# A change to a kernel

A Trainium2 kernel in raw Bass. Each change is traced through the code before it is run; then its result is given, and at the end why.

## The inputs

From the reference program:

~~~python
D_MODEL = 1024
BATCH = 1
SEQ = 512
DEPTH = 2
N_A_LAYERS = DEPTH // 2
N_B_LAYERS = DEPTH - N_A_LAYERS
HEAD_DIM = 64
RWKV_HEADS = D_MODEL // HEAD_DIM
DECAY_LORA = 64
AAA_LORA = 64
GATE_LORA = 160
ATTN_HEADS = D_MODEL // HEAD_DIM
KV_HEADS = 4
GROUP = ATTN_HEADS // KV_HEADS
WINDOW = 128
BLOCK = 128
D_FF = 2816
CONV_WIDTH = 3
RMS_EPS = 1e-6
GN_EPS = 64e-5
NEG_INF = -1e30
CHUNK = 64
Q_BLOCK = 128
N_BUCKETS = 32
MAX_DISTANCE = 128
A_HEADS = 4
A_HEAD_DIM = 64
A_V_DIM = 2 * A_HEAD_DIM
A_WIDTH = A_HEADS * A_V_DIM
B_HEADS = 8
B_HEAD_DIM = 64
B_WIDTH = B_HEADS * B_HEAD_DIM
IDX_HEADS = 8
IDX_DIM = 64
TOPK_MAX = 256
BIAS_HEADS = A_HEADS + B_HEADS
L0_WIDTH = A_WIDTH + B_WIDTH
L0_SIZES = (A_HEADS * 2 * A_HEAD_DIM, A_HEADS * 2 * A_HEAD_DIM, A_WIDTH,
            B_WIDTH, B_HEAD_DIM, B_HEAD_DIM,
            IDX_HEADS * IDX_DIM, IDX_DIM, IDX_HEADS,
            L0_WIDTH)
L0_COLS = sum(L0_SIZES)
C_HEADS = 16
C_NOPE = 64
C_ROPE = 32
C_V = 64
def setup_inputs(seed=0):
    out = dict(first_inputs(seed))
    for name, value in second_inputs(seed + 1).items():
        if name != "x":
            out[name + "_2"] = value
    return out
def setup_inputs(seed=0):
    import zlib
    import numpy as np
    out = dict(_drawn_inputs(seed))
    spreads = {}
    factors = {'w_decay1': 8.0,
     'w_decay2': 8.0,
     'sinks': 8.0,
     'conv_b': 3.357,
     'rel_bias_2': 3.871,
     'e_norm_2': 8.0,
     'e_lam_q1_2': 8.0,
     'e_lam_k1_2': 8.0,
     'e_lam_q2_2': 8.0,
     'e_lam_k2_2': 8.0,
     'e_subln_2': 8.0,
     'o_norm_2': 8.0,
     'o_q_norm_2': 8.0,
     'o_kv_norm_2': 8.0,
     'final_norm_2': 2.829}
    for name, (base, spread) in spreads.items():
        noise = np.random.default_rng([zlib.crc32(name.encode()), seed]).standard_normal(out[name].shape)
        drawn = base * np.exp(spread * noise) if base else spread * noise
        out[name] = __import__('jax').numpy.asarray(drawn.astype(out[name].dtype))
    for name, factor in factors.items():
        out[name] = (out[name] * factor).astype(out[name].dtype)
    return out
~~~

## The kernel

This version passes the check below. Parts that the changes do not touch are left out, as marked.

~~~python
from contextlib import ExitStack
import numpy as np
import concourse.bass as bass
from concourse import mybir
F32 = mybir.dt.float32
I32 = mybir.dt.int32
ALU = mybir.AluOpType
ACT = mybir.ActivationFunctionType
AX = mybir.AxisListType
P = 128
T = 512
D = 1024
KT = D // P
DFF = 2816
FT = DFF // P
HD = 64
CH = 64
NC = T // CH
PAIRS = D // (2 * HD)
QB = T // P
TOPK = min(256, T // 4)
# ... lines 22 to 74 left out
    at, n = {}, 0
    for name, a in parts.items():
        at[name] = (n, a.shape[1])
        n += a.shape[1]
    return at, np.concatenate([np.asarray(a, np.float32) for a in parts.values()], 1)
# ... lines 80 to 101 left out
LO, HI = slice(0, T // 2), slice(T // 2, T)
class Steps:
    def __init__(self, sem, names):
        self.sem, self.names, self.next = sem, names, 0
        self.index = {n: i for i, n in enumerate(names)}
        assert len(self.index) == len(names)
    def at(self, turn, name):
        return turn * len(self.names) + (self.index[name] + 1)
    def done(self, instruction, name):
        assert self.names[self.next % len(self.names)] == name, (self.names[self.next % len(self.names)], name)
        self.next += 1
        instruction.then_inc(self.sem, 1)
class Counts:
    def __init__(self, sem, turns):
        self.sem, self.next = sem, 0
        self.steps = [(turn, n) for turn, names in enumerate(turns) for n in names]
        self.value = {x: i + 1 for i, x in enumerate(self.steps)}
    def at(self, turn, name):
        return self.value[turn, name]
    def done(self, instruction, name):
        assert self.steps[self.next][1] == name, (self.steps[self.next], name)
        self.next += 1
        instruction.then_inc(self.sem, 1)
class Turns:
    def __init__(self, sem, names, before=0):
        self.sem, self.names, self.before, self.next = sem, names, before, 0
    def at(self, layer, i, s, name):
        n = len(self.names)
        return i * (2 * n) + ((layer * SEVENS + s + self.before) * n + self.names.index(name) + 1)
    def done(self, instruction, name):
        assert self.names[self.next % len(self.names)] == name, name
        self.next += 1
        instruction.then_inc(self.sem, 1)
class Kernel:
    def __init__(self, nc, ctx, ins, out):
        self.nc, self.ins, self.out, self.ctx = nc, ins, out, ctx
        self.arena = ctx.enter_context(nc.sbuf_tensor("arena", [P, ARENA], F32))
        self.ps = ctx.enter_context(nc.psum_tensor("banks", [P, 8, T], F32))
# ... lines 140 to 145 left out
    def sem(self, name):
        return self.ctx.enter_context(self.nc.semaphore(name))
    def at(self, off, *shape):
        n = int(np.prod(shape))
        assert off + n <= ARENA, (off, shape)
        v = self.arena[:, off:off + n]
        return v if len(shape) == 1 else v.rearrange(
            "p (a b) -> p a b", a=shape[0]) if len(shape) == 2 else v.rearrange(
            "p (a b c) -> p a b c", a=shape[0], b=shape[1])
# ... lines 155 to 157 left out
    def der(self, col, n=1):
        return self.arena[:, DER0 + col:DER0 + col + n] if isinstance(col, int) \
            else self.arena[:, bass.ds(col + DER0, n)]
# ... lines 161 to 210 left out
class TimeMix:
# ... lines 212 to 233 left out
        at = k.at
# ... lines 235 to 238 left out
        self.factor, self.var = at(SM0, QB), at(SM0 + QB, QB)
# ... lines 240 to 260 left out
        k, ps, V, S = self.k, self.k.ps, self.start_dve, self.start_pe
# ... lines 262 to 265 left out
        pe.wait_ge(V.sem, V.at(0, "r3"))
# ... lines 267 to 276 left out
        k, ps, V = self.k, self.k.ps, self.start_dve
# ... lines 278 to 292 left out
        k, A, V = self.k, self.start_act, self.start_dve
# ... lines 294 to 301 left out
        ps, S = self.k.ps, self.start_pe
# ... lines 303 to 306 left out
        ps, S = self.k.ps, self.start_pe
# ... lines 308 to 311 left out
        ps, S = self.k.ps, self.start_pe
# ... lines 313 to 315 left out
        k, V, A = self.k, self.start_dve, self.start_act
        def own(name):
            dve.wait_ge(V.sem, V.at(0, name))
# ... lines 319 to 326 left out
        for name, mix, cols in (("mu_w", 1, slice(0, HD)), ("mu_a", 4, slice(HD, P))):
# ... lines 328 to 330 left out
        dve.wait_ge(A.sem, A.at(0, "root"))
        V.done(dve.tensor_scalar(v, k.ps[:, 6, 0:QB], 1.0 / D, RMS_EPS, ALU.mult, ALU.add), "var")
# ... lines 333 to 352 left out
        for name, mix, out in (("k", 2, self.xk), ("g", 5, self.xg), ("r", 0, self.xr), ("v", 3, self.xv)):
# ... lines 354 to 368 left out
    def dense_tensor(self, pe, n, first, end):
        k, ps, A = self.k, self.k.ps, self.early_act
# ... lines 371 to 380 left out
        for j in range(first, end):
# ... lines 382 to 393 left out
            elif j == 8:
# ... lines 395 to 400 left out
                if n >= 2:
                    pe.wait_ge(self.tail_dve.sem, self.tail_dve.at(n - 2, "normed"))
# ... lines 403 to 454 left out
    def turned_tensor(self, pe, n, names):
        source = {"V": "V", "B": "BC", "K": "KC"}
# ... lines 457 to 465 left out
    def opening_tensor(self, pe, n):
        ps, S, V, E, A = self.k.ps, self.level_pe, self.level_dve, self.early_dve, self.early_act
# ... lines 468 to 470 left out
        if n:
            pe.wait_ge(self.scan_dve.sem, self.scan_dve.at(n - 1, "r1"))
# ... lines 473 to 483 left out
        self.turned_tensor(pe, n, ("V", "B"))
# ... lines 485 to 498 left out
    def levels_tensor(self, pe, n, fill):
        ps, S, V, A = self.k.ps, self.level_pe, self.level_dve, self.level_act
# ... lines 501 to 507 left out
        def inverse(lv, g, i):
# ... lines 509 to 546 left out
        ps, S, V, ar, vt = self.k.ps, self.level_pe, self.level_dve, self.ar[n % 2], self.by_chunk(self.t["VT"])
        pe.wait_ge(V.sem, V.at(n, "gram_k1"))
        pe.wait_ge(self.turned_act.sem, self.turned_act.at(n, "V"))
# ... lines 550 to 563 left out
        ps, S, V, A, L = self.k.ps, self.scan_pe, self.scan_dve, self.scan_act, self.level_dve
# ... lines 565 to 570 left out
        def at(c):
            return slice(c * CH, c * CH + CH)
# ... lines 573 to 627 left out
    def out_tensor(self, pe):
# ... lines 629 to 632 left out
        if t == 0:
            if m % 2 == 0:
                pe.wait_ge(k.landed[m // 2], 16 * (TURN["w_o"] + 1))
            if m < 2:
                pe.wait_ge(self.level_dve.sem, self.level_dve.at(PAIRS - 1, f"gram_k{m}"))
            if m == 3:
                pe.wait_ge(self.tail_dve.sem, self.tail_dve.at(PAIRS - 2, "normed"))
        pe.wait_ge(self.tail_dve.sem, self.tail_dve.at(t, "gated"))
        o = (m % 2 * KT + t) * P
        ins = pe.matmul(k.ps[:, self.OUT_BANK[m], :], k.ring[m // 2][:, o:o + P], k.h[:, t, :], start=t == 0, stop=False)
# ... lines 643 to 696 left out
    def early_scalar(self, act, n, names):
        k, ps, t = self.k, self.k.ps, self.t
        A, D_, V, S = self.early_act, self.dense_pe, self.early_dve, self.side_pe
        def since(steps, n, name):
            if n >= 0:
                act.wait_ge(steps.sem, steps.at(n, name))
# ... lines 703 to 748 left out
        w, bank = {"turned": (0, 5), "rhs": (1, 7)}[name]
# ... lines 750 to 755 left out
    def y_scalar(self, act, n):
        A, V = self.tail_act, self.tail_dve
        act.wait_ge(self.scan_pe.sem, self.scan_pe.at(n, "y"))
        if n:
            act.wait_ge(V.sem, V.at(n - 1, "normed"))
        A.done(act.activation(self.t["Y"], self.k.ps[:, 7, :], ACT.Copy), "y")
        A.done(act.activation(self.t["YSQ"], self.k.ps[:, 7, :], ACT.Square), "y_square")
    def y_root_scalar(self, act, n):
        act.wait_ge(self.tail_pe.sem, self.tail_pe.at(n, "var"))
# ... lines 765 to 771 left out
        S, A, c = self.level_pe, self.level_act, slice(4 * g, 4 * g + 4)
# ... lines 773 to 777 left out
        V, A, c = self.level_dve, self.level_act, slice(4 * g, 4 * g + 4)
# ... lines 779 to 829 left out
    def early_vector(self, dve, n, names):
        k, ps, t, A, V, S = self.k, self.k.ps, self.t, self.early_act, self.early_dve, self.side_pe
        by_chunk, ar = self.by_chunk, self.ar[n % 2]
        r, v = self.key_root, self.key_var
        def own(name):
            dve.wait_ge(V.sem, V.at(n, name))
        def ready(name):
            dve.wait_ge(A.sem, A.at(n, name))
        def since(steps, n, name):
            if n >= 0:
                dve.wait_ge(steps.sem, steps.at(n, name))
# ... lines 841 to 894 left out
        k, ps, S, V = self.k, self.k.ps, self.level_pe, self.level_dve
        def own(name):
            dve.wait_ge(V.sem, V.at(n, name))
# ... lines 898 to 905 left out
        V.done(dve.tensor_tensor(self.t[f"BON{n % 2}"], ps[:, 3, :], self.t["V"], ALU.mult), "bonus")
# ... lines 907 to 920 left out
        k, ps, S, V = self.k, self.k.ps, self.level_pe, self.level_dve
# ... lines 922 to 943 left out
        ps, S, V, ar = self.k.ps, self.scan_pe, self.scan_dve, self.ar[n % 2]
# ... lines 945 to 959 left out
        k, ps, t, V = self.k, self.k.ps, self.t, self.tail_dve
        r, v = self.y_root, self.y_var
        def own(name):
            dve.wait_ge(V.sem, V.at(n, name))
# ... lines 964 to 1025 left out
def stream(sp, k, name, first=0, end=None):
    slabs, width = STREAM[name]
    def slab(i, s, source):
        sp.wait_ge(k.used[s], i + TURN[name])
        sp.dma_start(k.ring[s][:, 0:width], source).then_inc(k.landed[s], 16)
    if end is None:
        with sp.Fori(0, slabs // 2) as i:
            for s in range(2):
                slab(i, s, k.ins[name][bass.ds(2 * i + s, 1), :, :].rearrange("a p n -> p (a n)"))
    else:
        for j in range(first, end):
            slab(j // 2, j % 2, k.ins[name][j, :, :])
TILES = {"w_o": 4, "o_attn": 4, "e_in": 26, "e_o": 8, "o_in": 24, "o_o": 8}
BASE = {}
_n = 0
# ... lines 1041 to 1047 stand in the diff
        self.summed, self.copied = k.sem("tile_summed"), k.sem("tile_copied")
    def start(self, act):
        act.drain().then_inc(self.copied, 4)
    def slab(self, pe, name, i, s, source, tiles=2, kt=KT, ready=None):
        k, base = self.k, BASE[name]
        pe.wait_ge(k.landed[s], i * 16 + (TURN[name] + 1) * 16)
        for m in range(tiles):
            j = (s * tiles + m) % 4
            pe.wait_ge(self.copied, i * (2 * tiles) + (base + s * tiles + m + 1))
            for t in range(kt):
                if ready and m == 0:
                    ready(t)
                ins = pe.matmul(k.ps[:, j, :], k.ring[s][:, (m * kt + t) * P:(m * kt + t + 1) * P],
                                source[:, t, :], start=t == 0, stop=t == kt - 1)
# ... lines 1062 to 1073 stand in the diff
                                start=i == 0, stop=i == KT - 1)
                if i == 0 and m == 0:
                    k.begun(ins, 0)
                if i == KT - 1:
                    ins.then_inc(self.summed, 1)
    def tensor_begun(self, pe, mix):
        k, name = self.k, "w_o"
        assert not mix.out_left
        pe.wait_ge(mix.tail_dve.sem, mix.tail_dve.at(PAIRS - 1, "gated"))
# ... lines 1083 to 1090 left out
    def tensor_halves(self, pe, name, source, bridge, n, loaded=None):
# ... lines 1092 to 1115 left out
    def landed_tensor(self, pe, name, n):
        pe.wait_ge(self.k.landed[n % 2], 16 * (TURN[name] + n // 2 + 1))
        return self.k.ring[n % 2], n % 2
    def free_tensor(self, pe, name, j):
        pe.wait_ge(self.copied, BASE[name] + j + 1)
    def tile_tensor(self, pe, name, j, ring, m, slot, ready=None, fill=None):
# ... lines 1122 to 1200 left out
class Down:
    ORDER = [1, 0, 3, 2, 5, 4, 7, 6]
    def __init__(self, k, up):
# ... lines 1204 to 1207 left out
        self.products, self.parts, self.weights, self.joined = (
            Counts(k.sem(f"down_{n}"), 2 * [x, x, x, y]) for n, x, y in zip(("products", "parts", "weights", "joined"), names, last))
# ... lines 1210 to 1216 left out
    def tensor(self, pe, layer, bridge, n):
        k, ps, up = self.k, self.k.ps, self.up
        S, A, W, J = self.products, self.parts, self.weights, self.joined
        name, actv = f"down{layer}", self.actv
        gated, crossed = 2 + layer * FT, layer * FT * 2
        last = FT // 2 - 1
        def product(n, bank, w, x, first, waits=None, after=None):
            for t in range(FT // 2):
                if waits:
                    waits(t)
                ins = pe.matmul(ps[:, bank, LO], w[:, t, :], x[:, t, :], start=first and t == 0, stop=t == last,
                                skip_group_check=not first)
                if after:
                    after(ins, t)
            S.done(ins, n)
# ... lines 1232 to 1234 left out
        for q in range(4):
            turn = 4 * layer + q
            one, two = self.raw(0, 0), self.raw(0, 1)
            def even_ready(t):
                if q == 0 and t in (0, last):
                    pe.wait_ge(up.used, gated + FT - (1 if t else 3))
            def odd_ready(t):
                if q == 0 and t in (0, last):
                    pe.wait_ge(up.used, gated + FT - (0 if t else 2))
# ... lines 1244 to 1288 left out
    def part_scalar(self, act, turn, name):
        product, bank, until = {"p1": ("P1", 0, "c11"), "u2": ("P6", 0, "c12"), "p5": ("P5", 1, "c22"), "u3": ("P7", 0, "c22")}[name]
        S, A, J = self.products, self.parts, self.joined
        act.wait_ge(S.sem, S.at(turn, product))
# ... lines 1293 to 1318 left out
    def weights_vector(self, dve, layer, q):
        k, S, W, turn = self.k, self.products, self.weights, 4 * layer + q
        a11, a12, a21, a22 = (self.raw(row, odd) for row in range(2) for odd in range(2))
        for slot in range(2):
            dve.wait_ge(k.landed[slot], (TURN[f"down{layer}"] + q + 1) * 16)
        for name, x, y, op, own, use in (("S1", a21, a22, ALU.add, None, "P5"), ("S2", self.s["S1"], a11, ALU.subtract, "S1", "P6"),
                                         ("S3", a11, a21, ALU.subtract, None, "P7"),
                                         ("S4", a12, self.s["S2"], ALU.subtract, "S2", "P3")):
# ... lines 1327 to 1332 left out
        ps, S, A, J, o = self.k.ps, self.products, self.parts, self.joined, bridge.o[n]
# ... lines 1334 to 1351 left out
    def late_vector(self, dve, layer, bridge, n, name):
        ps, S, J, o, turn = self.k.ps, self.products, self.joined, bridge.o[n], 4 * layer + 3
        if name == "P5":
            dve.wait_ge(S.sem, S.at(turn, "P5"))
# ... lines 1356 to 1403 left out
class Bridge:
    def __init__(self, k, lin, down):
        self.k, self.lin, self.down = k, lin, down
# ... lines 1407 to 1409 left out
        self.root = k.at(NSQ0 + 4 * T, 32)
# ... lines 1411 to 1436 left out
        bank, blocks = self.banks(n, norm)[0], self.blocks(norm)
# ... lines 1438 to 1445 left out
        bank, blocks = self.banks(n, norm)[1], self.blocks(norm)
# ... lines 1447 to 1465 left out
    def half_tile_scalar(self, act, n, h, i):
        ps, half = self.k.ps, (LO, HI)[h]
        act.wait_ge(self.half_summed, 4 * n + 4 * h + i + 1)
        self.half_scalar(act, n, h, i, ps[:, i, half])
        act.activation(self.o[n][:, 4 + i, half], ps[:, i, half], ACT.Copy).then_inc(self.half_copied, 1)
# ... lines 1471 to 1479 left out
        k, lin, D_ = self.k, self.lin, self.dve
# ... lines 1481 to 1528 left out
    def own(self, dve, n, name):
        dve.wait_ge(self.dve.sem, self.dve.at(0, f"{n}.{name}"))
    def inverse_vector(self, dve, n, norm):
        (r, v), b = self.factors(norm), self.blocks(norm)
        dve.wait_ge(self.act.sem, self.act.at(0, f"{n}.root{norm}"))
# ... lines 1534 to 1572 left out
        k, lin = self.k, self.lin
# ... lines 1574 to 1623 left out
class ConvUp:
    def __init__(self, k):
        self.k = k
        self.products = Turns(k.sem("up_products"), ["P1", "P5", "P6", "P3", "P7", "P2", "P4"])
# ... lines 1628 to 1637 left out
        self.summed, self.last_tap, self.taps, self.gelu, self.used = (
            k.sem(n) for n in ("up_summed", "up_last_tap", "up_taps", "up_gelu", "up_gated"))
# ... lines 1640 to 1647 left out
    def slab(self, pe, layer, pair, source, ready=None):
        k, name, base, s = self.k, f"up{layer}", layer * FT, pair % 2
        pe.wait_ge(k.landed[s], (TURN[name] + pair // 2 + 1) * 16)
# ... lines 1651 to 1661 left out
    def tensor(self, pe, layer, bridge, n):
# ... lines 1663 to 1665 left out
        self.slab(pe, layer, 2, k.h, ready=lambda t: bridge.wait_normed(pe, n, t))
# ... lines 1667 to 1675 left out
    def seven_tensor(self, pe, layer, i, s, first=False):
        k, ps, S, A, J, W = self.k, self.k.ps, self.products, self.parts, self.joined, self.weights
        a11, a12, _, a22 = self.raw(s)
        y, xa, xb = ps[:, UP + 2 * s, LO], ps[:, UP + 2 * s + 1, LO], ps[:, UP + 2 * s + 1, HI]
        def product(name, out, w, x, start):
            for q in range(4):
                ins = pe.matmul(out, w[:, q, :], x[:, q, :], start=start and q == 0, stop=q == 3, skip_group_check=not start)
                if name == "P1" and q == 0:
                    k.begun(ins, s)
            S.done(ins, name)
# ... lines 1686 to 1725 left out
    def part_scalar(self, act, layer, i, s, name):
        A, S = self.parts, self.products
        product, bank = {"p1": ("P1", 0), "p5": ("P5", 1), "u2": ("P6", 0), "u3": ("P7", 0), "c21": ("P4", 0)}[name]
        act.wait_ge(S.sem, S.at(layer, i, s, product))
# ... lines 1730 to 1734 left out
        J, A = self.joined, self.parts
# ... lines 1736 to 1821 left out
    def turned_vector(self, dve, layer, bridge, n):
        h = self.k.h
        b11, b12, b21, b22 = (h[:, odd::2, half] for odd in range(2) for half in (LO, HI))
        bridge.own(dve, n, f"h{KT - 1}")
        dve.wait_ge(self.summed, 2 * PLAIN * layer + 4)
        t1, t2, t3, t4 = self.t
        dve.tensor_tensor(t1, b12, b11, ALU.subtract).then_inc(self.turned, 1)
        dve.wait_ge(self.turned, 4 * layer + 1)
        dve.tensor_tensor(t2, b22, t1, ALU.subtract).then_inc(self.turned, 1)
        dve.tensor_tensor(t3, b22, b12, ALU.subtract).then_inc(self.turned, 1)
        dve.wait_ge(self.turned, 4 * layer + 2)
        dve.tensor_tensor(t4, b21, t2, ALU.subtract).then_inc(self.turned, 1)
    def cross_vector(self, dve, layer, q):
# ... lines 1835 to 1837 left out
        t2, t3, t4 = (tile(a, q) for a in self.cross)
        count = q * 4 + layer * FT * 2
        dve.wait_ge(self.used, q * 2 + (2 + layer * FT + 2))
        dve.tensor_tensor(t3, odd[:, HI], even[:, HI], ALU.subtract).then_inc(self.crossed, 1)
        dve.tensor_tensor(even[:, HI], even[:, HI], even[:, LO], ALU.subtract).then_inc(self.crossed, 1)
        dve.wait_ge(self.crossed, count + 2)
        dve.tensor_tensor(t2, odd[:, HI], even[:, HI], ALU.subtract).then_inc(self.crossed, 1)
        dve.wait_ge(self.crossed, count + 3)
        dve.tensor_tensor(t4, odd[:, LO], t2, ALU.subtract).then_inc(self.crossed, 1)
    def weights_vector(self, dve, layer, i, s, first=False):
        k, S, W = self.k, self.products, self.weights
        a11, a12, a21, a22 = self.raw(s % 2)
        dve.wait_ge(k.landed[s % 2], i * 16 + (TURN[f"up{layer}"] + (PLAIN + s) // 2 + 1) * 16)
        for name, x, y, op, own, use in (("S1", a21, a22, ALU.add, None, "P5"), ("S2", self.s["S1"], a11, ALU.subtract, "S1", "P6"),
                                         ("S4", a12, self.s["S2"], ALU.subtract, "S2", "P3"),
                                         ("S3", a11, a21, ALU.subtract, None, "P7")):
# ... lines 1854 to 1859 left out
        ps, S, A, J, p = self.k.ps, self.products, self.parts, self.joined, self.part
        bank = UP + 2 * s + 1
# ... lines 1862 to 1920 left out
class Attend:
# ... lines 1922 to 1925 left out
        self.scored, self.turned, self.summed = (Steps(k.sem(f"{name}_{e}"), ["x"]) for e in ("scored", "turned", "summed"))
# ... lines 1927 to 1974 left out
        for g, bank, heads in self.units(c):
# ... lines 1976 to 2006 left out
    def tensor(self, pe, ready, project, free, more=None):
# ... lines 2008 to 2018 left out
        for g, bank, heads in self.units(c):
# ... lines 2020 to 2044 left out
    def masks_vector(self, dve, c, sinks=None):
        part, n, b = self.couples[c]
        scale = -(96 ** -0.5) if part.latent else -1.0
        for w in range(2):
            raw = self.raw(c, w)
            wide = raw.shape[1]
            source = self.k.ps[:, w, 0:wide]
# ... lines 2052 to 2060 left out
            if second is not None:
                self.added.done(dve.tensor_tensor(raw, source, first, ALU.add), "x")
                dve.wait_ge(self.added.sem, self.added.at(self.add[c] + w, "x"))
                source, first = raw, second
# ... lines 2065 to 2088 left out
class Queries:
    def __init__(self, k, name, turn, pairs):
        self.k, self.turn, self.pairs = k, turn, pairs
        self.summed, self.copied = Steps(k.sem(f"{name}_queries_summed"), ["x"]), Steps(k.sem(f"{name}_queries_copied"), ["x"])
# ... lines 2093 to 2111 left out
    def ready_tensor(self, pe, n):
        pe.wait_ge(self.copied.sem, self.copied.at(n, "x"))
# ... lines 2114 to 2121 left out
class Window:
# ... lines 2123 to 2175 left out
    def kv_scalar(self, act, bridge):
# ... lines 2177 to 2185 left out
        for b in range(QB):
            act.activation(self.vt[:, b, :], k.ps[:, 2 + b // 2, (b % 2) * 256:(b % 2) * 256 + 256], ACT.Copy,
                           scale=r[:, b:b + 1]).then_inc(self.kv_act, 1)
    def tensor(self, pe, bridge, lin):
        Q, A = self.queries, self.attend
        def free(c, n):
            if n:
                pe.wait_ge(self.out.sem, self.out.at(n - 1, "x"))
        def between(s):
# ... lines 2195 to 2201 stand in the diff
        A.tensor(pe, lambda s, n: Q.ready_tensor(pe, n), between, free)
        between(None)
    def scalar(self, act):
        Q, A = self.queries, self.attend
        def more(s):
            Q.step_scalar(act, s, A)
# ... lines 2208 to 2217 left out
class Sevens:
# ... lines 2219 to 2222 left out
    def __init__(self, k, lin):
        self.k, self.lin = k, lin
# ... lines 2225 to 2229 left out
        self.products = Steps(k.sem("seven_products"), ["P1", "P5", "P6", "P3", "P7", "P2", "P4"])
# ... lines 2231 to 2234 left out
        self.turned = Steps(k.sem("seven_turned"), ["t1", "t2", "t3", "t4"])
        self.grouped = Steps(k.sem("seven_grouped"), [f"{t}_{i}" for i in range(4) for t in ("t1", "t2", "t3", "t4")])
        self.gates = [n for n in self.stage if n.endswith("in")]
        self.streams = [n for n in self.stage if n.endswith("_o")]
# ... lines 2239 to 2248 left out
    def input_blocks(x):
        return [x[:, odd::2, half] for odd in range(2) for half in (LO, HI)]
    def weight_blocks(self, slab):
        ring = self.k.ring[slab % 2][:, 0:16 * P].rearrange("p (m t c) -> p m t c", m=2, t=KT)
        return [ring[:, m, odd::2, :] for m in range(2) for odd in range(2)]
# ... lines 2254 to 2260 stand in the diff
        _, slot = lin.landed_tensor(pe, name, slab)
        lin.free_tensor(pe, name, j + 1)
        a11, a12, _, a22 = self.weight_blocks(slab)
        b11, _, b21, b22 = self.input_blocks(x)
        (t1, t2, t3, t4), s = self.t(name), self.s(name)
        y, xa, xb = self.sums(j)
# ... lines 2267 to 2278 stand in the diff
        pe.wait_ge(A.sem, A.at(n, "p1"))
        pe.wait_ge(W.sem, W.at(n, "S2"))
        pe.wait_ge(V.sem, V.at(stage, "t2" if whole else "t2_3"))
        product("P6", y, s["S2"], t2, False)
        pe.wait_ge(A.sem, A.at(n, "p5"))
        pe.wait_ge(W.sem, W.at(n, "S4"))
        product("P3", xa, s["S4"], b22, False)
        pe.wait_ge(A.sem, A.at(n, "u2"))
        pe.wait_ge(W.sem, W.at(n, "S3"))
        pe.wait_ge(V.sem, V.at(stage, "t3" if whole else "t3_3"))
# ... lines 2289 to 2291 left out
        pe.wait_ge(V.sem, V.at(stage, "t4" if whole else "t4_3"))
        product("P4", y, a22, t4, False)
    def part_scalar(self, act, name, p, j, part):
        product, bank = {"p1": ("P1", 0), "p5": ("P5", 1), "u2": ("P6", 0), "u3": ("P7", 0)}[part]
        act.wait_ge(self.products.sem, self.products.at(self.first[name] + p, product))
        self.parts.done(act.activation(self.part(name, p)[part], self.k.ps[:, j % 4 + bank, LO], ACT.Copy), part)
    def gate_scalar(self, act, name, p, j, dst, step):
        J, n = self.joined, self.turn_of(self.gates, name, p)
        if step == "c21":
            act.wait_ge(self.products.sem, self.products.at(self.first[name] + p, "P4"))
# ... lines 2302 to 2308 left out
    def turned_vector(self, dve, name, x):
        b11, b12, b21, b22 = self.input_blocks(x)
        t1, t2, t3, t4 = self.t(name)
        V, n = self.turned, self.gates.index(name)
        V.done(dve.tensor_tensor(t1, b12, b11, ALU.subtract), "t1")
        dve.wait_ge(V.sem, V.at(n, "t1"))
        V.done(dve.tensor_tensor(t2, b22, t1, ALU.subtract), "t2")
        V.done(dve.tensor_tensor(t3, b22, b12, ALU.subtract), "t3")
# ... lines 2317 to 2340 stand in the diff
        S, W, n, s = self.products, self.weights, self.first[name] + p, self.s(name)
        a11, a12, a21, a22 = self.weight_blocks(slab)
        x, y, op, own, use = {"S1": (a21, a22, ALU.add, None, "P5"), "S2": (s["S1"], a11, ALU.subtract, "S1", "P6"),
                              "S4": (a12, s["S2"], ALU.subtract, "S2", "P3"), "S3": (a11, a21, ALU.subtract, None, "P7")}[which]
        if which == "S1":
            dve.wait_ge(self.k.landed[slab % 2], 16 * (TURN[name] + slab // 2 + 1))
# ... lines 2347 to 2390 left out
class Second:
    def __init__(self, k, lin, bridge):
# ... lines 2393 to 2410 left out
        self.lat_act = Steps(k.sem("latent_norm_squared"), [f"square{t}" for t in range(5)] + ["root"])
        self.lat_dve = Steps(k.sem("latent_norm_inverse"), ["add1", "add2", "add4", "var0", "var1", "inverse", "r0", "r1", "r2", "r3",
# ... lines 2413 to 2416 left out
        self.even = Attend(k, "even", [
            Part("diff", 4, lambda n, w, b: self.queries.q[n % 2][w * HD:w * HD + HD, b * P:b * P + P],
                 lambda n, w, k0, k1: self.kg[w * HD:w * HD + HD, n, k0:k1],
                 lambda n, w, kb: self.va[:, kb, n * P:n * P + P], lambda n, w, b, wide: (self.bias[:, n, T - wide:T], None)),
            Part("sparse", 4, lambda n, w, b: self.queries.q[n % 2][w * HD:w * HD + HD, b * P:b * P + P],
                 lambda n, w, k0, k1: self.kg[w * HD:w * HD + HD, 4, k0:k1], lambda n, w, kb: self.vw[:, kb, 0:HD],
# ... lines 2423 to 2431 stand in the diff
        self.odd = Attend(k, "odd", [Part(
            "latent", PAIRS, lambda n, w, b: self.qt[n % 2 * 2 + w][:, b * P:b * P + P],
            lambda n, w, k0, k1: self.kt[n % 2 * 2 + w][:, k0:k1],
# ... lines 2435 to 2494 left out
    def even_in_scalar(self, act):
        lin, name = self.lin, "e_in"
        act.wait_ge(lin.copied, 4 + BASE[name] + 4)
        for b in range(QB):
            act.wait_ge(lin.summed, BASE[name] + 4 + b + 1)
            act.activation(self.vw[:, b, :], self.k.ps[:, b, 0:72], ACT.Copy)
            act.activation(self.va[:, b, 0:VALUES - 72], self.k.ps[:, b, 72:VALUES], ACT.Copy).then_inc(lin.copied, 1)
# ... lines 2502 to 2559 left out
    def setup_tensor(self, pe):
# ... lines 2561 to 2565 left out
        pe.matmul(k.ps[:, 5, 0:2], self.ones, k.der(44, 2), start=True, stop=True).then_inc(self.setup_pe, 1)
    def setup_scalar(self, act):
# ... lines 2568 to 2573 left out
        act.activation(k.der(40, 2), k.ps[:, 5, 0:2], ACT.Exp).then_inc(self.setup_act, 1)
# ... lines 2575 to 2583 left out
    def setup_vector(self, dve):
        k = self.k
        dve.tensor_tensor(k.der(44, 2), k.vec("lam", 0, 2), k.vec("lam", 2, 2), ALU.mult).then_inc(self.setup_dve, 1)
        dve.tensor_scalar(k.der(43), k.vec("subln"), 1.0 - LAM_INIT, None, ALU.mult)
        dve.wait_ge(self.setup_act, 2)
        dve.tensor_tensor(k.der(42), k.der(41), k.der(40), ALU.subtract).then_inc(self.setup_dve, 1)
# ... lines 2590 to 2596 left out
    def choose_vector(self, dve, part, parts):
        steps = [(i, b) for i in range(TOPK // 8) for b in range(1, QB)]
# ... lines 2599 to 2612 left out
        if part == parts - 1:
            dve.wait_ge(self.taken, len(steps) + 1)
            for b in range(1, QB):
                wide = self.idx[:, b, 0:(b + 1) * P]
                dve.tensor_scalar(wide, wide, 0.5 * TAKEN, MASKED, ALU.is_gt, ALU.mult)
    def even_tensor(self, pe):
        k, Q, A = self.k, self.queries, self.even
        def free(c, n):
# ... lines 2621 to 2626 stand in the diff
            n = s // 4 - 1
            if s % 4 == 3 and 0 <= n < 4:
                pe.wait_ge(self.norm_act.sem, self.norm_act.at(0, f"square{n}"))
# ... lines 2630 to 2634 left out
            if s % 2 == 0 and 0 <= n < 4:
                pe.wait_ge(self.norm_dve.sem, self.norm_dve.at(0, f"normed{n - 1}" if n else "r3"))
                r = self.factors()[0]
                for b in range(QB):
                    ins = pe.matmul(k.ps[:, 5, b * P:b * P + P], r[:, n * QB + b:n * QB + b + 1].broadcast_to([P, P]),
                                    self.ident, start=True, stop=True)
# ... lines 2641 to 2657 stand in the diff
    def even_scalar(self, act):
        k, Q, A = self.k, self.queries, self.even
        def more(s):
# ... lines 2661 to 2668 stand in the diff
            if s == 20:
                act.wait_ge(self.norm_pe.sem, self.norm_pe.at(0, "sum3"))
                self.norm_act.done(act.activation(self.factors()[0], k.ps[:, 5, 0:16], ACT.Sqrt, bias=k.eps, scale=1.0 / P), "root")
        Q.scalar(act, 0, A)
        A.scalar(act, more)
    def even_vector(self, dve):
        k, A, V = self.k, self.even, self.norm_dve
        def own(name):
            dve.wait_ge(V.sem, V.at(0, name))
        def step(ins, j):
            V.done(ins, f"r{j}")
            own(f"r{j}")
        def more(s):
# ... lines 2682 to 2687 stand in the diff
            if s == 21:
                r, v = self.factors()
                dve.wait_ge(self.norm_act.sem, self.norm_act.at(0, "root"))
                V.done(dve.tensor_scalar(v, k.ps[:, 5, 0:16], 1.0 / P, RMS_EPS, ALU.mult, ALU.add), "var")
                V.done(dve.reciprocal(r, r), "inverse")
                own("inverse")
                refined(dve, v, r, step)
# ... lines 2695 to 2710 stand in the diff
        k, lin, name = self.k, self.lin, "o_in"
        lin.tensor_after(pe, name, self.bridge, 4)
        ring, slot = lin.landed_tensor(pe, name, 2)
        for j in (4, 5):
            lin.tile_tensor(pe, name, j, ring, j % 2, slot,
                            ready=(lambda t: self.bridge.wait_normed(pe, 4, t)) if j == 4 else None)
# ... lines 2717 to 2723 left out
        pe.wait_ge(self.lat_dve.sem, self.lat_dve.at(0, "normed"))
# ... lines 2725 to 2741 left out
    def latent_spread_tensor(self, pe):
        k, V = self.k, self.lat_dve
        r, _ = self.factors()
        pe.wait_ge(V.sem, V.at(0, "r3"))
# ... lines 2746 to 2779 left out
    def odd_in_vector(self, dve):
        k, lin, bridge, name, V = self.k, self.lin, self.bridge, "o_in", self.lat_dve
        def own(step):
            dve.wait_ge(V.sem, V.at(0, step))
# ... lines 2784 to 2808 left out
        dve.wait_ge(self.lat_act.sem, self.lat_act.at(0, "root"))
# ... lines 2810 to 2827 left out
    def rope_vector(self, dve):
# ... lines 2829 to 2831 left out
        dve.tensor_tensor(self.rot[0][rows], self.kg[other, 5, :], trig[other], ALU.mult).then_inc(self.rope_dve, 1)
        dve.tensor_tensor(self.rot[1][rows], self.kg[rows, 5, :], trig[rows], ALU.mult).then_inc(self.rope_dve, 1)
# ... lines 2834 to 2861 left out
    def latent_tensor(self, pe):
        A = self.odd
        def ready(s, n):
            pe.wait_ge(self.odd_act.sem, self.odd_act.at(n, "k1"))
            pe.wait_ge(self.odd_dve.sem, self.odd_dve.at(n, "q1"))
        def project(s):
            n, what = (s + 5) // 4, (s + 5) % 4
            if n < PAIRS and what < 3:
                self.project_tensor(pe, n, ("q0", "q1", "k")[what])
# ... lines 2871 to 2877 stand in the diff
        for what in ("q0", "q1", "k"):
            self.project_tensor(pe, 0, what)
# ... lines 2880 to 2885 stand in the diff
            eng.wait_ge(self.odd.scored.sem, self.odd.scored.at(8 * (n - 2) + 7, "x"))
    def pair_scalar(self, act, n, what):
        k, S = self.k, self.odd_pe
# ... lines 2889 to 2911 left out
    def latent_vector(self, dve):
        A = self.odd
        def more(s):
# ... lines 2915 to 2921 left out
            if s == 26:
                dve.wait_ge(self.odd_pe.sem, self.odd_pe.at(PAIRS - 1, "k"))
                dve.wait_ge(self.odd_out.sem, self.odd_out.at(5, "x"))
# ... lines 2925 to 2949 left out
    def vector(self, dve):
# ... lines 2951 to 2958 left out
        dve.wait_ge(self.odd_out.sem, self.odd_out.at(PAIRS - 1, "x"))
# ... lines 2960 to 2963 left out
def program(nc, ins, out):
    with ExitStack() as ctx:
        k = Kernel(nc, ctx, ins, out)
        mix, lin, up, win = TimeMix(k), Linear(k), ConvUp(k), Window(k)
# ... lines 2968 to 2979 left out
        def _(sp):
# ... lines 2981 to 2987 left out
            sp.dma_start(k.arena[:, CONST0 + first:CONST0 + CR.shape[1]], ins["consts_rwkv"][:, first:]).then_inc(mix.masks_loaded, 16)
            stream(sp, k, "w_mix")
            stream(sp, k, "w_o", 0, 3)
            sp.wait_ge(mix.tail_dve.sem, mix.tail_dve.at(PAIRS - 1, "gated"))
# ... lines 2992 to 3067 left out
def laid_out(i):
# ... lines 3069 to 3086 left out
    mix = []
# ... lines 3088 to 3141 left out
~~~

## The check

Each version is built for the chip and then run in the instruction-level simulator with its race detector on. The run must end, and the outputs must be finite and agree with the reference within bounds. A version can fail by a data race, a semaphore race, a deadlock, NaN or inf, wrong values, a read of memory that it has not written, or a refusal by the build. The simulator fills memory that was never written with NaN and refuses most reads of bytes that still belong to an earlier tile.

## Change 1, to the kernel above

~~~diff
--- before.py
+++ after.py
@@ -1041,7 +1041,7 @@
 for _name, _tiles in TILES.items():
     BASE[_name] = _n
     _n += _tiles
-EARLY_PARTS = {28: (0,), 29: (1,), 30: (2,), 31: (3,), 32: (4, 5), 33: (6,), None: (7,)}
+EARLY_PARTS = {27: (0,), 28: (1,), 29: (2,), 30: (3,), 31: (4,), 32: (5,), 33: (6,), None: (7,)}
 class Linear:
     def __init__(self, k):
         self.k = k
@@ -1062,12 +1062,13 @@
                 if m == 0 and t == 0:
                     k.begun(ins, s)
             ins.then_inc(self.summed, 1)
-    def early_tensor(self, pe, name, s, order, source, ready):
+    def early_tensor(self, pe, name, s, order, source, ready, free):
         k = self.k
         for i in EARLY_PARTS.get(s, ()):
             t = order[i]
             if i == 0:
                 pe.wait_ge(k.landed[0], 16 * (TURN[name] + 1))
+                free()
             ready(t)
             for m in range(2):
                 ins = pe.matmul(k.ps[:, 6 + m, :], k.ring[0][:, (m * KT + t) * P:(m * KT + t + 1) * P], source[:, t, :],
@@ -2195,7 +2196,7 @@
             if s is not None:
                 Q.step_tensor(pe, s)
             lin.early_tensor(pe, "o_attn", s, range(KT), self.k.at(MIX0, KT, T),
-                             lambda t: pe.wait_ge(self.out.sem, self.out.at(t, "x")))
+                             lambda t: pe.wait_ge(self.out.sem, self.out.at(t, "x")), lambda: Q.ready_tensor(pe, PAIRS - 1))
         bridge.wait_normed(pe, 1, KT - 1)
         Q.tensor(pe, 0, Q.AHEAD)
         pe.wait_ge(self.kv_act, QB)
@@ -2254,7 +2255,15 @@
     def sums(self, j):
         ps = self.k.ps
         return ps[:, j % 4, LO], ps[:, j % 4 + 1, LO], ps[:, j % 4 + 1, HI]
+    def open_tensor(self, pe, name, j, slab, x):
+        self.lin.landed_tensor(pe, name, slab)
+        self.lin.free_tensor(pe, name, j + 1)
+        w, b11 = self.weight_blocks(slab)[0], self.input_blocks(x)[0]
+        for q in range(4):
+            ins = pe.matmul(self.sums(j)[0], w[:, q, :], b11[:, q, :], start=q == 0, stop=q == 3)
+        self.products.done(ins, "P1")
     def tensor(self, pe, name, p, j, slab, x):
+        opened = name in self.streams and p == 0
         k, lin, S, A, W, n = self.k, self.lin, self.products, self.parts, self.weights, self.first[name] + p
         whole = name in self.gates
         V, stage = (self.turned, self.gates.index(name)) if whole else (self.grouped, self.streams.index(name))
@@ -2267,12 +2276,13 @@
         def product(name, out, w, x, start):
             for q in range(4):
                 ins = pe.matmul(out, w[:, q, :], x[:, q, :], start=start and q == 0, stop=q == 3, skip_group_check=not start)
-                if name == "P1" and q == 0:
+                if name == ("P5" if opened else "P1") and q == 0:
                     k.begun(ins, slot)
                 if name == "P4" and q == 2:
                     ins.then_inc(lin.summed, 2)
             S.done(ins, name)
-        product("P1", y, a11, b11, True)
+        if not opened:
+            product("P1", y, a11, b11, True)
         pe.wait_ge(W.sem, W.at(n, "S1"))
         pe.wait_ge(V.sem, V.at(stage, "t1" if whole else "t1_3"))
         product("P5", xa, s["S1"], t1, True)
@@ -2317,24 +2327,26 @@
         dve.wait_ge(V.sem, V.at(n, "t2"))
         V.done(dve.tensor_tensor(t4, b21, t2, ALU.subtract), "t4")
     GROUPS = {"e_o": (0, 2, 1, 3), "o_o": (0, 1, 2, 3)}
-    def group_vector(self, dve, name, i, x):
+    def group_vector(self, dve, name, i, x, steps=(0, 1)):
         q = self.GROUPS[name][i]
         b11, b12, b21, b22 = (b[:, q, :] for b in self.input_blocks(x))
         t1, t2, t3, t4 = (t[:, q, :] for t in self.t(name))
         V, n = self.grouped, self.streams.index(name)
-        V.done(dve.tensor_tensor(t1, b12, b11, ALU.subtract), f"t1_{i}")
-        dve.wait_ge(V.sem, V.at(n, f"t1_{i}"))
-        V.done(dve.tensor_tensor(t2, b22, t1, ALU.subtract), f"t2_{i}")
-        V.done(dve.tensor_tensor(t3, b22, b12, ALU.subtract), f"t3_{i}")
-        dve.wait_ge(V.sem, V.at(n, f"t2_{i}"))
-        V.done(dve.tensor_tensor(t4, b21, t2, ALU.subtract), f"t4_{i}")
+        if 0 in steps:
+            V.done(dve.tensor_tensor(t1, b12, b11, ALU.subtract), f"t1_{i}")
+            dve.wait_ge(V.sem, V.at(n, f"t1_{i}"))
+            V.done(dve.tensor_tensor(t2, b22, t1, ALU.subtract), f"t2_{i}")
+        if 1 in steps:
+            V.done(dve.tensor_tensor(t3, b22, b12, ALU.subtract), f"t3_{i}")
+            dve.wait_ge(V.sem, V.at(n, f"t2_{i}"))
+            V.done(dve.tensor_tensor(t4, b21, t2, ALU.subtract), f"t4_{i}")
     def ahead_vector(self, dve, name, s, x):
-        if s in (26, 28, 30):
-            self.group_vector(dve, name, (s - 26) // 2, x)
-        if s == 31:
+        if 26 <= s < 32:
+            self.group_vector(dve, name, (s - 26) // 2, x, (s % 2,))
+        if s == 32:
             self.weight_vector(dve, name, 0, 1, "S1")
             self.weight_vector(dve, name, 0, 1, "S2")
-        if s == 32:
+        if s == 33:
             self.weight_vector(dve, name, 0, 1, "S4")
             self.weight_vector(dve, name, 0, 1, "S3")
     def weight_vector(self, dve, name, p, slab, which):
@@ -2423,9 +2435,9 @@
                  lambda n, w, b, wide: (self.bias[:, 2 * n + 4 + w, T - wide:T], self.idx[:, b, 0:wide]))])
         self.oc, self.osq = k.at(OC0, 4, T), k.at(OSQ0, 2, T)
         self.norm_pe = Steps(k.sem("even_norm_summed"), [f"sum{n}" for n in range(4)] + [f"spread{n}" for n in range(4)])
-        self.norm_act = Steps(k.sem("even_norm_squared"), [f"{e}{n}" for n in range(4) for e in ("copy", "square")] + ["root"])
-        self.norm_dve = Steps(k.sem("even_norm_inverse"), ["var", "inverse", "r0", "r1", "r2", "r3"]
-                              + [f"{e}{n}" for n in range(4) for e in ("normed", "gated")])
+        self.norm_act = Steps(k.sem("even_norm_squared"), [f"square{n}" for n in range(4)] + ["root"])
+        self.norm_dve = Steps(k.sem("even_norm_inverse"), [f"gated{n}" for n in range(4)] + ["var", "inverse", "r0", "r1", "r2", "r3"]
+                              + [f"normed{n}" for n in range(4)])
         self.even_out, self.odd_out = Steps(k.sem("even_out"), ["x"]), Steps(k.sem("odd_out"), ["x"])
         self.qt, self.kt = [k.at(QT0 + i * T, T) for i in range(4)], [k.at(KT0 + i * T, T) for i in range(4)]
         late = k.const(CA_AT, "late")
@@ -2621,6 +2633,7 @@
             pair = c // QB
             if 1 <= pair <= 4:
                 pe.wait_ge(self.norm_act.sem, self.norm_act.at(0, f"square{pair - 1}"))
+                pe.wait_ge(self.norm_dve.sem, self.norm_dve.at(0, f"gated{pair - 1}"))
             elif pair > 4:
                 pe.wait_ge(self.even_out.sem, self.even_out.at(pair - 5, "x"))
         def more(s):
@@ -2641,17 +2654,18 @@
                 self.norm_pe.done(ins, f"spread{n}")
         def ready(t):
             if t < 4:
-                pe.wait_ge(self.norm_dve.sem, self.norm_dve.at(0, f"gated{t}"))
+                pe.wait_ge(self.norm_dve.sem, self.norm_dve.at(0, f"normed{t}"))
             else:
                 pe.wait_ge(self.even_out.sem, self.even_out.at(t - 4, "x"))
         def between(s):
             if s is not None:
                 Q.step_tensor(pe, s)
-            self.lin.early_tensor(pe, "e_o", s, (4, 0, 5, 1, 2, 3, 6, 7), self.mix, ready)
+            self.lin.early_tensor(pe, "e_o", s, (4, 0, 5, 1, 2, 3, 6, 7), self.mix, ready, lambda: Q.ready_tensor(pe, PAIRS - 1))
         pe.wait_ge(self.index_act.sem, self.index_act.at(23, "x"))
         Q.tensor(pe, 0, Q.AHEAD)
         pe.wait_ge(self.lin.copied, 4 + BASE["e_in"] + 26)
         A.tensor(pe, lambda s, n: Q.ready_tensor(pe, s // QB), between, free, more)
+        self.sevens.open_tensor(pe, "e_o", 2, 1, self.mix)
         between(None)
     def factors(self):
         return self.k.at(ST0 + 32, 16), self.k.at(ST0 + 48, 16)
@@ -2661,8 +2675,7 @@
             Q.step_scalar(act, s, A)
             n = s // 4 - 1
             if s % 4 == 1 and 0 <= n < 4:
-                act.wait_ge(A.summed.sem, A.summed.at(4 * n + 3, "x"))
-                self.norm_act.done(act.activation(self.oc[:, n, :], k.ps[:, 4, :], ACT.Copy), f"copy{n}")
+                act.wait_ge(self.norm_dve.sem, self.norm_dve.at(0, f"gated{n}"))
                 if n >= 2:
                     act.wait_ge(self.norm_pe.sem, self.norm_pe.at(0, f"sum{n - 2}"))
                 self.norm_act.done(act.activation(self.osq[:, n % 2, :], k.ps[:, 4, :], ACT.Square), f"square{n}")
@@ -2682,6 +2695,9 @@
             if s < 32 - self.EARLY:
                 self.choose_vector(dve, self.EARLY + s, 32)
             pair = s // 4 - 1
+            if s % 4 == 1 and 0 <= pair < 4:
+                dve.wait_ge(A.summed.sem, A.summed.at(4 * pair + 3, "x"))
+                V.done(dve.tensor_tensor(self.oc[:, pair, :], k.ps[:, 4, :], self.kg[:, pair + 6, :], ALU.mult), f"gated{pair}")
             if s % 4 == 1 and pair >= 4:
                 dve.wait_ge(A.summed.sem, A.summed.at(4 * pair + 3, "x"))
                 self.even_out.done(dve.tensor_tensor(self.mix[:, pair, :], k.ps[:, 4, :], self.kg[:, pair + 6, :], ALU.mult), "x")
@@ -2695,16 +2711,14 @@
             n = (s - 23) // 2
             if s % 2 == 1 and 0 <= n < 4:
                 dve.wait_ge(self.norm_pe.sem, self.norm_pe.at(0, f"spread{n}"))
-                oc = self.oc[:, n, :]
-                V.done(dve.scalar_tensor_tensor(oc, oc, k.der(43), k.ps[:, 5, :], ALU.mult, ALU.mult), f"normed{n}")
-                own(f"normed{n}")
-                V.done(dve.tensor_tensor(self.mix[:, n, :], oc, self.kg[:, n + 6, :], ALU.mult), f"gated{n}")
+                V.done(dve.scalar_tensor_tensor(self.mix[:, n, :], self.oc[:, n, :], k.der(43), k.ps[:, 5, :], ALU.mult, ALU.mult),
+                       f"normed{n}")
             if s == 26:
-                own("gated1")
+                own("normed1")
             if s == 28:
                 dve.wait_ge(self.even_out.sem, self.even_out.at(1, "x"))
             if s == 30:
-                own("gated3")
+                own("normed3")
             self.sevens.ahead_vector(dve, "e_o", s, self.mix)
         A.vector(dve, more, lam=self.lam)
     def odd_in_tensor(self, pe):
@@ -2871,7 +2885,8 @@
             out(s)
         def out(s):
             self.lin.early_tensor(pe, "o_o", s, range(KT), self.mix,
-                                  lambda t: pe.wait_ge(self.odd_out.sem, self.odd_out.at(t, "x")))
+                                  lambda t: pe.wait_ge(self.odd_out.sem, self.odd_out.at(t, "x")),
+                                  lambda: ready(None, PAIRS - 1))
         def free(c, n):
             if n:
                 pe.wait_ge(self.odd_out.sem, self.odd_out.at(n - 1, "x"))
@@ -2880,6 +2895,7 @@
         self.project_tensor(pe, 1, "q0")
         pe.wait_ge(self.lin.copied, 4 + BASE["o_in"] + 24)
         A.tensor(pe, ready, project, free)
+        self.sevens.open_tensor(pe, "o_o", 2, 1, self.mix)
         out(None)
     def free_pair(self, eng, n):
         if n >= 2:
~~~

### Trace

1. The hunks, in order.
- `EARLY_PARTS`: the early matmuls into PSUM banks 6 and 7 start at step 27, one part per step.
- `early_tensor`: new argument `free`, called at `i == 0`.
- `Window.between`: `free` is `Q.ready_tensor(pe, PAIRS - 1)`.
- New `Sevens.open_tensor`: product P1 into bank `j % 4`, half LO, semaphore `products`; `opened` is true for streams at `p == 0`.
- `Sevens.tensor`: P1 is skipped when opened, and `k.begun` moves to P5.
- `group_vector` is split in two halves; `ahead_vector` runs them at steps 26 to 31 and the weights at 32 and 33.
- `norm_act` loses `copy{n}`; `norm_dve` becomes gated0..3, var, inverse, r0..r3, normed0..3.
- `free` in `even_tensor` also waits on `gated{pair - 1}`.
- `ready` waits on `normed{t}`; `open_tensor` for "e_o" precedes `between(None)`.
- `even_scalar`: the Copy of bank 4 and the wait on `A.summed` go, and a wait on `gated{n}` comes.
- `even_vector`: a new `tensor_tensor` from bank 4 and `kg` into `oc`; `normed` writes `mix`; the `own` names change.
- `latent_tensor`: a `free` lambda, and `open_tensor` for "o_o".

2. Does the `norm_dve` name order match the issue order? `gated{pair}` is issued at s = 5, 9, 13, 17 with values 1 to 4. `var` to `r3` come at s = 21 with values 5 to 10, and `normed0..3` at s = 23, 25, 27, 29 with values 11 to 14. `norm_act` runs square0..3 at 5, 9, 13, 17 and root at 20. Both assertions in `done` hold.

3. Are the readers of bank 4 apart? VectorE waits on `A.summed.at(4 * pair + 3, "x")`, value 4 for pair 0 and 16 for pair 3, then reads the bank. ScalarE waits on `gated{n}` before Square, so it follows both the sum and the VectorE read. The Trainium skill, PSUM — Partial Sum Buffer, states that even two readers on one bank and quadrant collide; the `gated{n}` wait separates them. TensorE overwrites bank 4 only after `square{pair - 1}` and `gated{pair - 1}`. The new instruction has one PSUM input and runs on VectorE, which is legal.

4. Can these waits close a cycle? ScalarE at step 5 waits for VectorE step 5, which waits for TensorE sum 3. The old ScalarE code waited on that same sum at step 5, so it needs no later ScalarE work. The old VectorE code waited on the sum only for `pair >= 4`, with the same index formula. The sum would have to need VectorE work after step 5 to block, and with the identical step offset for pairs 4 to 7 it does not. The bodies of `Attend` are left out.

5. Are the values kept? Before: `oc = psum`, `oc = oc * der43 * spread`, `mix = oc * kg`. After: `oc = psum * kg`, `mix = oc * der43 * spread`. The product only changes its association in fp32, and Square still reads the ungated bank 4. The write of `oc[:, n]` and its read in `normed{n}` are on the same engine. `own("inverse")` at s = 21 waits for value 6, which includes all four gated increments, so the read at 23 onward is ordered. The gate tiles `kg[:, 6..9]` are read earlier than before, from s = 5; that read follows a TensorE sum, which follows `pe.wait_ge(self.lin.copied, 4 + BASE["e_in"] + 26)`, the count of all e_in tiles copied. The writer of `oc` moved from ScalarE to VectorE at the same step; the value of `OC0` is left out.

6. Do the early parts for "e_o" wait for anything too late? The order is (4, 0, 5, 1, 2, 3, 6, 7).
- s = 27, t = 4: `even_out` 0, written by VectorE at s = 21.
- s = 28, t = 0: normed0, from s = 23.
- s = 29, t = 5: from s = 25.
- s = 30, t = 1: normed1, from s = 25.
- s = 31, t = 2: normed2, from s = 27.
- s = 32, t = 3: normed3, from s = 29.
- s = 33, t = 6: from s = 29.
- None, t = 7: from s = 33.

Each producer is at least four steps ahead up to s = 31 and three at s = 32. All eight parts appear once, `start` at i = 0 and `stop` at i = 7. For "o_o" and "o_attn", t = 6 stays at step 33 and t = 0..5 move one step earlier or stay.

7. Are banks 6 and 7 free at step 27? `free()` waits for query copy `PAIRS - 1` = 7, or for `k1` and `q1` of pair 7 in the latent case. There `n, what = (s + 5) // 4, (s + 5) % 4` projects pair 7 at s = 23, 24, 25, and `out(s)` comes after it in `project`. The last projection is therefore issued before the wait. For `Queries`, pair 7 is needed at s = 28, but the step at which `step_tensor` projects it and `step_scalar` copies it is left out.

8. Does the split of `group_vector` keep its names and waits? Steps 26 and 27 give t1_0, t2_0, then t3_0, t4_0, and steps 30 and 31 give group 2: the order of `grouped` is unchanged. With `GROUPS["e_o"] = (0, 2, 1, 3)`, group 0 reads tiles 0 and 1 behind `own("normed1")` at 26. Group 1 reads tiles 4 and 5 behind `even_out.at(1)` at 28, and group 2 reads tiles 2 and 3 behind `own("normed3")` at 30. The odd halves follow those waits on the same queue, and t4 keeps its wait on t2. The weights need step 33 to exist on VectorE; pair 7 is gated at s = 33, which shows it does. S1 keeps its wait on `landed`.

9. Which bytes does `open_tensor` touch? With j = 2 and slab 1 it writes `ps[:, 2, LO]` after `landed[1]` and after `copied >= BASE + 3`. With the initial 4, `copied` stands at BASE + 4 once the previous layer's tiles are copied, so this passes. `b11` is `x[:, 0::2, LO]`, tiles 0, 2, 4, 6. TensorE has waited for tiles 4, 0, 2 and 6 at s = 27, 28, 31 and 33 for "e_o", and for t = 0..6 for "o_o". Tile 7, not yet awaited, is odd and unread.

10. Is bank 2 still in use by attention? `masks_vector` reads banks 0 and 1, and `even_vector` reads 4 and 5. Whether `Attend` holds bank 2 until its last matmuls is left out. P1 follows all of `A.tensor` on TensorE, and the Trainium skill, PSUM — Partial Sum Buffer, states that matmuls start and complete in program order. The removed position stood behind the wait for tile 7, which follows the last sum; that sum is itself issued before `open_tensor`, after its inputs were awaited.

11. Is accumulation disturbed? P1 starts and stops in bank 2, the part for t = 7 accumulates in banks 6 and 7, and their written bits are separate. P6 later adds onto `y` after the `p1` wait. `products` still sees P1 then P5. `k.begun` fires once per slab, now at the first P5 matmul, so the counts of `used` keep their totals; its body is left out.

12. No fault follows from the printed lines. The riskiest new access is the P1 write into bank 2 ahead of `between(None)`, closed by `self.lin.free_tensor(pe, name, j + 1)` and by its place after `A.tensor`. Next is the earlier start in banks 6 and 7, closed by `free()`. The forecast is a pass, with a data race on a PSUM bank as the main remaining risk.

Verdict before the run: it passes the check (chance of passing: 69 in 100).

### Result

The version passed the check. It also gave the right result on a Trainium2 chip.

## Why change 1 passed

A near version failed with a data race:

~~~text
PsumBankConflict: PSUM bank conflict (core 0): DVE READ(banks) and the earlier Activation READ(banks) both use PSUM bank 4, partitions 0-31, and nothing orders them: the earlier instruction is Activation instruction #1112 and engine DVE is only synchronized with Activation instructions through #1109.
Prior Instruction I-11530 : ACT Activation wait:S[even_summed]>=4 out=[dt.float32@arena_set+48350:[[52992, 128], [1, 512]]] in=[dt.float32@banks_set+2048:[[4096, 128], [1, 512]], 0, 1, 0] func=ActivationFunctionType.Square  update:S[even_norm_squared]++1
[cut]
~~~

From that version to this one:

~~~diff
--- before.py
+++ after.py
@@ -2676,5 +2676,5 @@
             n = s // 4 - 1
             if s % 4 == 1 and 0 <= n < 4:
-                act.wait_ge(A.summed.sem, A.summed.at(4 * n + 3, "x"))
+                act.wait_ge(self.norm_dve.sem, self.norm_dve.at(0, f"gated{n}"))
                 if n >= 2:
                     act.wait_ge(self.norm_pe.sem, self.norm_pe.at(0, f"sum{n - 2}"))
~~~

The change gave PSUM bank 4 readers on two engines for pairs 0 to 3. The ScalarE Copy into `oc` became the VectorE `tensor_tensor(self.oc[:, pair, :], k.ps[:, 4, :], ...)`, while ScalarE kept its Square of the same bank. The Trainium skill, PSUM — Partial Sum Buffer, states that two engines on one bank and quadrant at once collide, reads against reads included, and the message applies the same rule.

The line that keeps it right is `act.wait_ge(self.norm_dve.sem, self.norm_dve.at(0, f"gated{n}"))`. The increment sits on the VectorE read, which waits for the sum, so the order is sum, VectorE read, Square.

The near version waited on `A.summed.at(4 * n + 3, "x")` there instead. For n = 0 that is turn 3 of a one-name list, 3 × 1 + 1 = 4, matching `wait:S[even_summed]>=4` on I-11530, the Square in the message. VectorE waits on the same value, so both readers are released together with nothing between them. The VectorE instruction is not printed; it is likely the `gated0` read. Before the change that wait was enough, because Copy and Square both ran on ScalarE and VectorE read bank 4 only for `pair >= 4`. No chip run of the near version is shown.

The trace in hindsight. Step 3 decided it: it named the two readers of bank 4 and the `gated{n}` wait between them. Step 12 left that place out of its ranking of risks.

Step 9 is false in "after `copied >= BASE + 3`": `open_tensor` calls `free_tensor` with `j + 1` = 3, and `free_tensor` waits for `BASE[name] + j + 1`, which is BASE + 4. The count of BASE + 4 that step 9 gives still meets that wait, so its conclusion stands. Step 6 holds on a recount: the leads are 6, 5, 4, 5 and 4 for s = 27 to 31, then 3 at s = 32 and 4 at s = 33.

Steps 4, 5, 7, 10 and 11 rested on left-out lines (`Attend`, `OC0`, `step_tensor`, `begun`). The simulator run settles them for the check: no cycle, no race reported on banks 2, 6 or 7.

To carry over. When one of two reads of a PSUM bank and quadrant moves to another engine, check that a semaphore orders the two readers against each other; both waiting on the producing matmul leaves them free to collide.
